# A change to a kernel

A Trainium2 kernel in Tile for eight cores. Each change is traced through the code before it is run; then its result is given, and at the end why.

## The inputs

From the reference program:

~~~python
D_MODEL = 2048
BATCH = 1
SEQ = 256
DEPTH = 1
GDN_HEADS = 16
GDN_HEAD_K = 128
GDN_HEAD_V = 128
GDN_CONV = 4
GDN_CHUNK = 64
QK_W = GDN_HEADS * GDN_HEAD_K
V_W = GDN_HEADS * GDN_HEAD_V
SC_WIDTH = 2048
SC_CONV = 3
D_FF = -(-8 * D_MODEL // (3 * 256)) * 256
EPS = 1e-6
IN_SIZES = (QK_W, QK_W, V_W, V_W, GDN_HEADS, GDN_HEADS, SC_WIDTH, SC_WIDTH, SC_WIDTH, D_MODEL, D_MODEL)
IN_WIDTH = sum(IN_SIZES)
kernel_name = "hybrid_gdn_shortconv_gated_merge"
_drawn_inputs = setup_float32
def setup_float32(seed: int = 0) -> dict:
    key = jax.random.key(0)
    ks = jax.random.split(key, 17)
    L = DEPTH
    nrm = lambda k, shape, fan_in: jax.random.normal(k, shape, jnp.float32) * (fan_in ** -0.5)
    gain = lambda k, shape: 1.0 + 0.02 * jax.random.normal(k, shape, jnp.float32)
    return {
        "x": jax.random.normal(ks[0], (BATCH, SEQ, D_MODEL), jnp.float32),
        "ln_mix_g": gain(ks[1], (L, D_MODEL)),
        "w_in": nrm(ks[2], (L, D_MODEL, IN_WIDTH), D_MODEL),
        "conv_qkv_w": nrm(ks[3], (L, GDN_CONV, 2 * QK_W + V_W), GDN_CONV),
        "A_log": jnp.log(jax.random.uniform(ks[4], (L, GDN_HEADS), jnp.float32, 1.0, 16.0)),
        "dt_bias": 0.1 * jax.random.normal(ks[5], (L, GDN_HEADS), jnp.float32),
        "gdn_norm_g": gain(ks[6], (L, GDN_HEAD_V)),
        "w_proj_a": nrm(ks[7], (L, V_W, D_MODEL), V_W),
        "conv_sc_w": nrm(ks[8], (L, SC_CONV, SC_WIDTH), SC_CONV),
        "w_proj_b": nrm(ks[9], (L, SC_WIDTH, D_MODEL), SC_WIDTH),
        "w_out": nrm(ks[10], (L, D_MODEL, D_MODEL), D_MODEL),
        "ln_ffn_g": gain(ks[11], (L, D_MODEL)),
        "w_gate": nrm(ks[12], (L, D_MODEL, D_FF), D_MODEL),
        "w_up": nrm(ks[13], (L, D_MODEL, D_FF), D_MODEL),
        "w_down": nrm(ks[14], (L, D_FF, D_MODEL), D_FF),
        "ln_final_g": gain(ks[15], (D_MODEL,)),
    }
def setup_float32(seed=0):
    import zlib
    import numpy as np
    out = dict(_drawn_inputs(seed))
    spreads = {}
    factors = {'dt_bias': 8.0, 'gdn_norm_g': 8.0, 'ln_ffn_g': 4.446, 'ln_final_g': 2.748}
    for name, (base, spread) in spreads.items():
        noise = np.random.default_rng([zlib.crc32(name.encode()), seed]).standard_normal(out[name].shape)
        drawn = base * np.exp(spread * noise) if base else spread * noise
        out[name] = __import__('jax').numpy.asarray(drawn.astype(out[name].dtype))
    for name, factor in factors.items():
        out[name] = (out[name] * factor).astype(out[name].dtype)
    return out
def setup_inputs():
    return {k: jnp.asarray(v).astype(jnp.bfloat16) for k, v in setup_float32(0).items()}
~~~

## The kernel

This version passes the check below. Parts that the changes do not touch are left out, as marked.

~~~python
import numpy as np
import ml_dtypes
import concourse.bass as bass
from concourse import mybir
AX = ("core_a", "core_b", "hbm")
BF = mybir.dt.bfloat16
F32 = mybir.dt.float32
AF = mybir.ActivationFunctionType
OP = mybir.AluOpType
AXX = mybir.AxisListType.X
D = 2048
KT = 16
EPS = 1e-6
GROUPS = [list(range(8))]
def input_shard_spec():
    col = (None, None, AX)
    return {
        "w_proj_a": col,
        "w_proj_b": col,
        "w_out": col,
        "w_gate": col,
        "w_up": col,
# ... lines 23 to 29 left out
def _consts():
    i = np.arange(128)
    cols = []
    cols.append((i[:, None] <= i[None, :]) * 1.0)
    low = lambda m: -1.0 * (
        (i[:, None] // (2 * m) == i[None, :] // (2 * m))
        & ((i[:, None] // m) % 2 == 1)
        & ((i[None, :] // m) % 2 == 0)
    )
    cols.append(low(1).T)
    for m in (2, 4, 8, 16, 32, 64):
        cols.append(low(m).reshape(128, 64 // m, 2, m)[:, :, 0, :].reshape(128, 64))
    return np.concatenate(cols, axis=1).astype(ml_dtypes.bfloat16)
def kernel(tc, ins, outs):
    nc = tc.nc
    out = outs[0]
    V, A, G, PE, SP = nc.vector, nc.scalar, nc.gpsimd, nc.tensor, nc.sync
    x = ins["x"][0]
    w_in = ins["w_in"][0]
    wa, wb, wo = ins["w_proj_a"][0], ins["w_proj_b"][0], ins["w_out"][0]
    wg, wu, wd = ins["w_gate"][0], ins["w_up"][0], ins["w_down"][0]
    cdram = nc.inline_tensor(_consts(), name="gdn_consts")
    import contextlib
    es = contextlib.ExitStack()
    with es, nc.allow_non_contiguous_dma(reason="small parameter loads"), nc.allow_low_precision(reason="bf16 operands"):
        per = es.enter_context(tc.sbuf_pool(name="per", bufs=1))
        wpool = es.enter_context(tc.sbuf_pool(name="w8", bufs=6))
        def P(shape, dt, name):
            return per.tile(shape, dt, name=name)
        wgu = P([128, KT, 1408], BF, "wgu")
        ex = [P([128, 8, 2, 128], BF, f"ex{i}") for i in range(6)]
        ob_all, oa_all, mg_all = ex[0:2], ex[2:4], ex[4:6]
        h_all = [P([128, 8, 256], BF, f"h_all{h}") for h in range(2)]
        s_all = [P([128, 8, 1 + h // 3 * 2], F32, f"s_all{h}") for h in range(4)]
        cst = P([128, 640], BF, "cst")
        idn = P([128, 2, 128], BF, "idn")
        negm_t = P([128, 128], F32, "negm")
        ident, ones, utri, negm, nm1T = idn[:, 0], idn[:, 1], cst[:, 0:128], negm_t[:], cst[:, 128:256]
        nmask = {m: cst[:, 256 + 64 * k:320 + 64 * k] for k, m in enumerate((2, 4, 8, 16, 32, 64))}
        xT_own = P([128, 2, 256], BF, "xT_own")
        vec = P([128, 49], F32, "vec")
        gmix, cw, csc, ng, gffn = vec[:, 0:16], vec[:, 16:40], vec[:, 40:46], vec[:, 46:47], vec[:, 47:49]
        gfin = P([128, 256], BF, "gfin")
        hT = [P([128, 2, 128], BF, f"hT{h}") for h in range(2)]
        tga = P([128, 2, 256], F32, "tga")
        tgb = P([128, 2, 256], F32, "tgb")
        hpay = [P([128, 256], BF, f"hpay{h}") for h in range(2)]
        mpay = [P([128, 2, 128], BF, f"mpay{h}") for h in range(2)]
        rbc = [P([128, 128], F32, f"rbc{h}") for h in range(2)]
        mhalf = P([128, 4], F32, "mhalf")
        phalf = P([128, 2, 2], F32, "phalf")
        warm = P([128, 128], BF, "warm")
        V.memset(warm[:], 0.0)
        G.memset(ident, 0.0)
        G.affine_select(out=ident, in_=ident, compare_op=OP.not_equal, fill=1.0, base=0, pattern=[[-1, 128]], channel_multiplier=1)
        V.memset(ones, 1.0)
        V.memset(mhalf[:], -0.5)
        V.memset(phalf[:], 0.5)
        stA = es.enter_context(contextlib.ExitStack())
        ccA = stA.enter_context(tc.collective(
            replica_groups=GROUPS,
            shared_outs=[t[:] for t in (*ex, *h_all, *s_all)],
            sems=16))
        semA = iter(ccA.sems)
        def rsqrt(dst, src, eps, scale=1.0):
            V.tensor_scalar(dst, src, scale, eps, OP.mult, OP.add)
            return G.tensor_tensor(dst, dst, mhalf[:, 0:dst.shape[1]], op=OP.pow)
        def dep(later, earlier, cls):
            tc.add_manual_dep(later.ins, earlier.ins.name,
                              mybir.DependencyInfo(cls, mybir.DependencyReason.DATA), reason="kernel order")
        def after(later, earlier):
            dep(later, earlier, mybir.DependencyClass.NoSync)
        stream = []
        def wdma(dst, src, ahead=5):
            i = SP.dma_start(out=dst, in_=src)
            if len(stream) >= ahead:
                dep(i, stream[-ahead], mybir.DependencyClass.Sync)
            if stream:
                after(i, stream[-1])
            stream.append(i)
            if 3 <= len(stream) < 9:
                dst, src = small.pop(0)
                after(SP.dma_start(out=dst, in_=src), i)
            return i
        def rms(dst, src):
            flat = src[:].rearrange("p r c -> p (r c)")
            i = V.tensor_scalar(flat, flat, 1.0, EPS, OP.mult, OP.add, accum_out=dst[:])
            G.tensor_tensor(dst[:], dst[:], mhalf[:, 0:1], op=OP.pow)
            return i
        def allgather(cc, sem, dst, src, pat):
            inc = cc.remote_dma_broadcast_einops(dst, src, remote_sem=sem, repeat=pat)
            cc.wait_inc(sem, inc, acquire=[dst])
        def send_part(cc, sem, dst, src, pat):
            return cc.remote_dma_broadcast_einops(dst, src, remote_sem=sem, repeat=pat)
        with contextlib.ExitStack() as early:
            ep = early.enter_context(tc.sbuf_pool(name="early", bufs=1))
            def E(shape, dt, name, tag=None):
                if tag:
                    return ep.tile(shape, dt, name=name, tag=tag, bufs=1)
                return ep.tile(shape, dt, name=name)
            def T2(shape, name):
                return ep.tile(shape, F32, name=name, tag="f2", bufs=4)
            def T1(shape, name):
                return ep.tile(shape, BF, name=name, tag="b1", bufs=3)
            xt = wpool.tile([128, 2, D], BF, name="xt", tag="w8")
            xnT = E([128, KT, 256], BF, "xnT")
            wab = E([128, KT, 32], BF, "wab")
            def load_x(eng, c):
                sl = slice(c * 512, (c + 1) * 512)
                return eng.dma_start(out=xt[:, :, sl], in_=x[:, sl].rearrange("(a p) f -> p a f", p=128))
            xi = [load_x(SP, c) for c in range(3)]
            for c in range(2):
                after(xi[c + 1], xi[c])
            vrowA = E([16, 128], BF, "vrowA")
            vrowB = E([9, 128], BF, "vrowB")
            cvr = E([4, 3, 256], BF, "cvr")
            alog = E([128, 2], BF, "alog")
            dtb = E([128, 2], BF, "dtb")
            A.dma_start(out=vrowA[:], in_=ins["ln_mix_g"][0].rearrange("(k p) -> k p", p=128))
            pid = nc.partition_id()
            small = [
                (cvr[:], ins["conv_qkv_w"][0].rearrange("t (s e) -> t s e", s=3)[:, :, bass.ds(pid * 256, 256)]),
                (vrowB[0:6, :], ins["conv_sc_w"][0].rearrange("t (h c) -> (t h) c", h=2)),
                (vrowB[6:7, :], ins["gdn_norm_g"][:, :]),
                (vrowB[7:9, :], ins["ln_ffn_g"][0].rearrange("(h c) -> h c", h=2)),
                (alog[:], ins["A_log"][0].partition_broadcast(128)),
                (dtb[:], ins["dt_bias"][0].partition_broadcast(128)),
            ]
            levels = (2, 4, 8, 16, 32, 64)
            Zn = {(m, a): E([128, 2, 128], BF, f"Zn{m}_{a}") for m in levels for a in range(2)}
            for m in levels:
                for a in range(2):
                    zero = G.memset(Zn[m, a][:], 0.0)
            def load_sq(src, name):
                t = wpool.tile([128, KT, 256], BF, name=name, tag="w8")
                for qd in range(4):
                    wdma(t[:, qd * 4:(qd + 1) * 4, :], src[qd * 512:(qd + 1) * 512, :].rearrange("(k p) c -> p k c", p=128))
                return t
            def load_in(off, name):
                return load_sq(w_in[:, bass.ds(pid * 256 + off, 256)], name)
            w_k = wpool.tile([128, KT, 256], BF, name="w_k", tag="w8")
            for qd in range(4):
                wdma(w_k[:, qd * 4:(qd + 1) * 4, :], w_in[qd * 512:(qd + 1) * 512, bass.ds(pid * 256 + 2048, 256)].rearrange("(k p) c -> p k c", p=128))
                if qd == 0:
                    after(stream[0], xi[2])
                if qd == 1:
                    after(load_x(SP, 3), stream[1])
            w_v = load_in(4096, "w_v")
            wdma(wab[:], w_in[:, 8192:8224].rearrange("(k p) c -> p k c", p=128))
            w_q = load_in(0, "w_q")
            wdma(cst[:], cdram[:, :])
            w_z = load_in(6144, "w_z")
            after(SP.dma_start(out=gfin[:], in_=ins["ln_final_g"][:].partition_broadcast(128)), stream[-1])
            w_ga = load_in(14368, "w_ga")
            w_c = load_in(8224 + 2048, "w_c")
            w_h = load_in(8224 + 4096, "w_h")
            w_b = load_in(8224, "w_b")
            w_gb = load_in(14368 + 2048, "w_gb")
            w_pa = load_sq(wa, "w_pa")
            w_pb = load_sq(wb, "w_pb")
            w_o = load_sq(wo, "w_o")
            wgu_parts = [(o, src, c0, wdt, k, kp)
                         for o, src, c0, wdt, kp in ((896, wg, 0, 256, 4), (1152, wu, 0, 256, 4), (0, wg, 256, 448, 2), (448, wu, 256, 448, 2))
                         for k in range(0, KT, kp)]
            def load_wgu(n, hold=None, ahead=3):
                for o, src, c0, wdt, k, kp in wgu_parts[:n]:
                    i = wdma(wgu[:, k:k + kp, o:o + wdt],
                             src[k * 128:(k + kp) * 128, c0:c0 + wdt].rearrange("(k p) c -> p k c", p=128), ahead)
                    if hold is not None:
                        dep(i, hold, mybir.DependencyClass.Sync)
                        hold = None
                del wgu_parts[:n]
            load_wgu(5)
            ps1 = early.enter_context(tc.psum_pool(name="psA", bufs=1))
            def proj_ps(name):
                return ps1.tile([128, 2, 256], F32, name=name, tag="proj", bufs=3)
            def big_ps(name, shape=(128, 4, 128), dt=F32):
                return ps1.tile(list(shape), dt, name=name, tag="big", bufs=3)
            def inv_ps(name, a, shape, dt=F32):
                return ps1.tile(list(shape), dt, name=name, tag=f"inv{a}", bufs=1)
            tsl = lambda a: slice(a * 128, (a + 1) * 128)
            A.preload_act_table_set("natural_log_exp_and_others")
            wps = proj_ps("wps")
            for i in range(21):
                PE.matmul(wps[:, 0, 0:128], warm[:], warm[:], start=True, stop=True)
            evacs, evacs_a = [], []
            seq = []
            def in_order(i):
                if seq:
                    after(i, seq[-1])
                seq[:] = [i]
                return i
            def transpose_x(c):
                for j in range(2):
                    if not j:
                        tp = big_ps("tpx", (128, 2, 256), BF)
                    elif c < 3:
                        tp = inv_ps("tpx", c % 2, (128, 2, 256), BF)
                    else:
                        tp = ps1.tile([128, 2, 256], BF, name="tpx", tag="proj", bufs=3)
                    k0 = c * 4 + j * 2
                    for k in range(2):
                        for a in range(2):
                            in_order(PE.transpose(tp[:, k, tsl(a)], xt[:, a, (k0 + k) * 128:(k0 + k + 1) * 128], ident))
                    if c == j == 0:
                        gps0 = big_ps("gps0", (128, 16), BF)
                        in_order(PE.transpose(gps0[:], vrowA[:], ident[0:16, 0:16]))
                        V.tensor_copy(gmix, gps0[:])
                    if j == 0:
                        evacs.append(V.tensor_tensor(xnT[:, k0:k0 + 2, :], tp[:], gmix[:, k0:k0 + 2].unsqueeze(2).to_broadcast([128, 2, 256]), OP.mult))
                    else:
                        for k in range(2):
                            ev_a = A.activation(xnT[:, k0 + k, :], tp[:, k, :], AF.Copy, scale=gmix[:, k0 + k:k0 + k + 1])
                        evacs_a.append(ev_a)
            kps = [proj_ps(f"kps{ct}")[:, 0, :] for ct in range(2)]
            def project_k(c):
                for k in range(4 * c, 4 * c + 4):
                    for ct in range(2):
                        in_order(PE.matmul(kps[ct], w_k[:, k, ct * 128:(ct + 1) * 128], xnT[:, k, :], start=(k == 0), stop=(k == KT - 1)))
            for c in range(3):
                transpose_x(c)
            project_k(0)
            project_k(1)
            transpose_x(3)
            xop = inv_ps("xop", 0, (128, 2, 256), BF)
            for ct in range(2):
                for a in range(2):
                    in_order(PE.transpose(xop[:, ct, tsl(a)], xt[:, a, bass.ds(pid * 256 + ct * 128, 128)], ident))
            project_k(2)
            project_k(3)
            ss = E([128, 2, 4], F32, "ss")
            rs = E([128, 2], F32, "rs")
            junkA = T1([128, 512], "junkA")
            junkV = T1([128, 512], "junkV")
            for c in range(4):
                sl = slice(c * 512, (c + 1) * 512)
                i = V.scalar_tensor_tensor(junkV[:], xt[:, 0, sl], 1.0, xt[:, 0, sl], OP.mult, OP.mult, accum_out=ss[:, 0, c:c + 1])
                ia = A.activation(junkA[:], xt[:, 1, sl], AF.Square, accum_out=ss[:, 1, c:c + 1])
                if c:
                    after(i, evacs[max(c, 2)])
                    after(ia, evacs_a[max(c, 2)])
            V.reduce_sum(rs[:], ss[:], axis=AXX)
            after(rsqrt(rs[:], rs[:], EPS, 1.0 / D), zero)
            after(A.activation(xT_own[:], xop[:], AF.Copy), ia)
            rb = E([128, 256], F32, "rb")
            rb2 = E([128, 256], F32, "rb2")
            def row_broadcast(dst, src, n):
                dgf = T2([128, n, 128], "dgf")
                dg = T1([128, 2, n, 128], "dg")
                for i in range(n):
                    V.tensor_scalar(dgf[:, i, :], ident, src[:, i:i + 1], None, OP.mult)
                V.tensor_copy(dg[:, 0], dgf[:])
                V.tensor_tensor(dg[:, 1], dgf[:], dg[:, 0], OP.subtract)
                rp = big_ps("rp", (128, n * 128))
                for i in range(2):
                    mm = PE.matmul(rp[:], ones, dg[:, i].rearrange("p n t -> p (n t)"), start=(i == 0), stop=(i == 1))
                A.activation(dst, rp[:], AF.Copy)
                return mm
            vps2 = [proj_ps("vps0")[:, 0, :]]
            def project_v(ct, k0=0, k1=KT):
                for k in range(k0, k1):
                    in_order(PE.matmul(vps2[ct], w_v[:, k, ct * 128:(ct + 1) * 128], xnT[:, k, :], start=(k == 0), stop=(k == KT - 1)))
            project_v(0, 0, 8)
            pst = big_ps("pst", (128, 40), BF)
            for s in range(3):
                for h in range(2):
                    i = s * 2 + h
                    in_order(PE.transpose(pst[:, i * 4:i * 4 + 4], cvr[:, s, h * 128:(h + 1) * 128], ident[0:4, 0:4]))
            in_order(PE.transpose(pst[:, 24:33], vrowB[:], ident[0:9, 0:9]))
            project_v(0, 8, 16)
            in_order(row_broadcast(rb[:], rs, 2))
            V.tensor_copy(vec[:, 16:49], pst[:, 0:33])
            V.tensor_scalar(ng, ng, float(np.sqrt(128.0)), None, OP.mult)
            gffn2 = E([128, 2], F32, "gffn2")
            V.tensor_scalar(gffn2[:], gffn, 0.5, None, OP.mult)
            A.activation(rb2[:], rb[:], AF.Square)
            rbb = rb[:].unsqueeze(1).to_broadcast([128, 2, 256])
            last_mm, mms = [], []
            def proj(w, name):
                ps = proj_ps(name)
                mms.clear()
                for ct in range(2):
                    for k in range(KT):
                        i = PE.matmul(ps[:, ct, :], w[:, k, ct * 128:(ct + 1) * 128], xnT[:, k, :], start=(k == 0), stop=(k == KT - 1))
                        mms.append(i)
                last_mm[:] = [i]
                return ps
            vps2.append(big_ps("vps1", (128, 256))[:])
            project_v(1)
            abps = big_ps("abps", (128, 2, 32))
            for a in range(2):
                for k in range(KT):
                    PE.matmul(abps[:, a, :], xnT[:, k, tsl(a)], wab[:, k, :], start=(k == 0), stop=(k == KT - 1))
            ab = E([128, 2, 2, 2], F32, "ab")
            abv = abps[:].rearrange("p a (j e) -> p a j e", j=2)[:, :, :, bass.ds(pid * 2, 2)]
            for a in range(2):
                V.tensor_scalar(ab[:, a], abv[:, a], rs[:, a:a + 1], None, OP.mult)
            b_, a_ = ab[:, :, 0, :], ab[:, :, 1, :]
            beta = E([128, 2, 2], F32, "beta")
            e0 = A.activation(beta[:], b_, AF.Exp, scale=-1.0)
            nega = E([128, 2], F32, "nega")
            after(A.activation(nega[:], alog[:], AF.Exp), e0)
# ... lines 332 to 334 left out
            y = E([128, 2, 2], F32, "y")
            V.tensor_tensor(y[:], a_, dtb[:].unsqueeze(1).to_broadcast([128, 2, 2]), OP.add)
            sp = E([128, 2, 2], F32, "sp")
            A.activation(sp[:], y[:], AF.Abs)
            A.activation(sp[:], sp[:], AF.Exp, scale=-1.0)
            A.activation(sp[:], sp[:], AF.Ln, bias=1.0)
            V.scalar_tensor_tensor(sp[:], y[:], 0.0, sp[:], OP.max, OP.add)
            gg = E([128, 2, 2], F32, "gg")
            V.tensor_tensor(gg[:], sp[:], nega[:].unsqueeze(1).to_broadcast([128, 2, 2]), OP.mult)
            ghi = E([128, 2, 2], BF, "ghi")
            glo = E([128, 2, 2], BF, "glo")
            V.tensor_copy(ghi[:], gg[:])
            split = V.tensor_tensor(glo[:], gg[:], ghi[:], OP.subtract)
            gbc = ep.tile([128, 2, 4, 128], BF, name="gbc", tag="f2", bufs=4)
            G.tensor_copy(gbc[:, 0], ghi[:].rearrange("p a h -> p (a h)").unsqueeze(2).to_broadcast([128, 4, 128]))
            G.tensor_copy(gbc[:, 1], glo[:].rearrange("p a h -> p (a h)").unsqueeze(2).to_broadcast([128, 4, 128]))
            gps = big_ps("gps", (128, 3, 2))
            for a in range(2):
                PE.matmul(gps[:, a, :], utri, ghi[:, a, :], start=True, stop=False)
                PE.matmul(gps[:, a, :], utri, glo[:, a, :], start=False, stop=True)
            PE.matmul(gps[:, 2, :], ones, ghi[:, 0, :], start=True, stop=False)
            PE.matmul(gps[:, 2, :], ones, glo[:, 0, :], start=False, stop=True)
            Gc = E([128, 3, 2], F32, "Gc")
            V.tensor_copy(Gc[:], gps[:])
            grow = big_ps("grow")
            for u in range(4):
                PE.matmul(grow[:, u, :], gbc[:, 0, u, :], utri, start=True, stop=False)
                PE.matmul(grow[:, u, :], gbc[:, 1, u, :], utri, start=False, stop=True)
            DT = E([128, 4, 128], F32, "DT")
            after(V.tensor_scalar(negm, utri, 1e30, -1e30, OP.mult, OP.add), split)
# ... lines 365 to 378 left out
            def evac_pre(ps, name):
                pre = ep.tile([128, 2, 259], BF, name=name + "_pre", tag="pre", bufs=3)
                G.memset(pre[:, :, 0:3], 0.0)
                for h in range(2):
                    V.tensor_tensor(pre[:, h, 3:], ps[h], rb[:], OP.mult)
                return pre
            def conv_silu(pre, s, name):
                acc = T2([128, 2, 256], name + "_acc")
                r = E([128, 2, 256], BF, name)
                for h in range(2):
                    c0 = (s * 2 + h) * 4
                    if s == 1:
                        V.tensor_scalar(acc[:, h, :], pre[:, h, 0:256], cw[:, c0:c0 + 1], None, OP.mult)
                    else:
                        A.activation(acc[:, h, :], pre[:, h, 0:256], AF.Copy, scale=cw[:, c0:c0 + 1])
                    for t in range(1, 4):
                        V.scalar_tensor_tensor(acc[:, h, :], pre[:, h, t:t + 256], cw[:, c0 + t:c0 + t + 1], acc[:, h, :], OP.mult, OP.add)
                    after(A.activation(r[:, h, :], acc[:, h, :], AF.Silu), tbl)
                return r
            kpre = evac_pre(kps, "k")
            vpre = evac_pre(vps2, "v")
            kT = conv_silu(kpre, 1, "kT")
            ksq = T1([128, 2, 256], "ksq")
            for h in range(2):
                A.activation(ksq[:, h, :], kT[:, h, :], AF.Square)
            KK = big_ps("KK")
            for h in range(2):
                for a in range(2):
                    PE.matmul(KK[:, a * 2 + h, :], kT[:, h, tsl(a)], kT[:, h, tsl(a)], start=True, stop=True)
            kss = big_ps("kss", (128, 2, 2))
            for u in range(4):
                a, h = u // 2, u % 2
                PE.matmul(kss[:, a, h:h + 1], ksq[:, h, tsl(a)], ones[:, 0:1], start=True, stop=True)
            nk2 = E([128, 2, 2], F32, "nk2")
            V.tensor_scalar(nk2[:], kss[:], EPS, None, OP.add)
            snk = E([128, 2, 2], F32, "snk")
            G.tensor_tensor(snk[:], nk2[:], phalf[:], op=OP.pow)
# ... lines 416 to 418 left out
            AT = E([128, 4, 128], BF, "AT", "s3")
            XX = [E([128, 2, 2, 128], BF, f"XX{a}", f"s{4 + a}") for a in range(2)]
            def bc2(m):
                return m.unsqueeze(1).to_broadcast([128, 2, 128])
            for a in range(2):
                for h in range(2):
                    u = a * 2 + h
                    V.scalar_tensor_tensor(AT[:, u, :], KK[:, u, :], c1[:, a, h:h + 1], DT[:, u, :], OP.mult, OP.mult)
                t1 = T1([128, 2, 128], f"t1_{a}")
                V.tensor_tensor(t1[:], AT[:, 2 * a:2 * a + 2, :], bc2(nm1T), OP.mult)
                V.tensor_tensor(XX[a][:, 1], t1[:], bc2(ident), OP.add)
                xp = inv_ps("xp0", a, (128, 2, 128))
                for h in range(2):
                    PE.matmul(xp[:, h, :], XX[a][:, 1, h, :], ident, start=True, stop=True)
                xx_copy = A.activation(XX[a][:, 0], xp[:], AF.Copy)
            def par(ap, m, odd):
                return ap.rearrange("p (b two m) -> p b two m", two=2, m=m)[:, :, odd, :]
            def par2(ap, m, odd):
                return ap.rearrange("p h (b two m) -> p h b two m", two=2, m=m)[:, :, :, odd, :]
            def cmp2(ap, m):
                return ap.rearrange("p h (b m) -> p h b m", m=m)
            zp_first = None
            for m in levels:
                for a in range(2):
                    zp = inv_ps("zp", a, (128, 2, 64))
                    for h in range(2):
                        i = PE.matmul(zp[:, h, :], AT[:, 2 * a + h, :], par(XX[a][:, 0, h, :], m, 0), start=True, stop=True)
                        zp_first = zp_first or i
                    mk = nmask[m].rearrange("p (b m) -> p b m", m=m).unsqueeze(1).to_broadcast([128, 2, 64 // m, m])
                    V.tensor_tensor(par2(Zn[m, a][:], m, 0), cmp2(zp[:], m), mk, OP.mult)
                    xp = inv_ps("xp", a, (128, 2, 2, 64))
                    if m < 64:
                        for h in range(2):
                            PE.matmul(xp[:, 0, h, :], XX[a][:, 1, h, :], par(Zn[m, a][:, h, :], m, 0), start=True, stop=True)
                    for h in range(2):
                        PE.matmul(xp[:, 1, h, :], Zn[m, a][:, h, :], par(XX[a][:, 1, h, :], m, 1), start=True, stop=True)
                    for w in ((0, 1) if m < 64 else (1,)):
                        dst = par2(XX[a][:, w], m, w)
                        V.tensor_tensor(dst, dst, cmp2(xp[:, w], m), OP.add)
            vT = conv_silu(vpre, 2, "vT")
            vtp = big_ps("vtp", (128, 8, 128), BF)
            for h in range(2):
                for a in range(2):
                    PE.transpose(vtp[:, 4 + a * 2 + h, :], kT[:, h, tsl(a)], ident)
            for h in range(2):
                for a in range(2):
                    PE.transpose(vtp[:, a * 2 + h, :], vT[:, h, tsl(a)], ident)
            vtok = E([128, 4, 128], BF, "vtok", "s0")
            kdec = E([128, 2, 128], BF, "kdec", "h0")
            kneg = E([128, 2, 128], BF, "kneg", "h1")
            for h in range(2):
                after(A.activation(kneg[:, h, :], vtp[:, 6 + h, :], AF.Copy, scale=neG[:, h:h + 1]), xx_copy)
                A.activation(kdec[:, h, :], vtp[:, 4 + h, :], AF.Copy, scale=kd[:, h:h + 1])
            for u in range(4):
                A.activation(vtok[:, u, :], vtp[:, u, :], AF.Copy, scale=snk[:, u // 2, u % 2:u % 2 + 1])
            qps = proj(w_q, "qps")
            qT = conv_silu(evac_pre([qps[:, h, :] for h in range(2)], "q"), 0, "qT")
            qsq = E([128, 2, 256], BF, "qsq", "s1")
            A.activation(qsq[:], qT[:], AF.Square, scale=float(np.sqrt(EPS * 128 * 128)))
            yp = inv_ps("yp", 0, (128, 2, 128))
            u0 = E([128, 2, 128], BF, "u0")
            u1 = E([128, 2, 128], BF, "u1")
            for h in range(2):
                PE.matmul(yp[:, h, :], XX[0][:, 1, h, :], vtok[:, h, :], start=True, stop=True)
            for h in range(2):
                V.tensor_scalar(u0[:, h, :], yp[:, h, :], c1[:, 0, h:h + 1], None, OP.mult)
            wps1 = inv_ps("wps1", 1, (128, 2, 128))
            for h in range(2):
                PE.matmul(wps1[:, h, :], kneg[:, h, :], XX[1][:, 1, h, :], start=True, stop=True)
            wT = E([128, 2, 128], BF, "wT")
            A.activation(wT[:], wps1[:], AF.Copy)
            sps = inv_ps("sps", 0, (128, 2, 128))
            for h in range(2):
                PE.matmul(sps[:, h, :], kdec[:, h, :], u0[:, h, :], start=True, stop=True)
            S = E([128, 2, 128], BF, "S")
            A.activation(S[:], sps[:], AF.Copy)
            yp1 = inv_ps("yp1", 1, (128, 2, 128))
            for h in range(2):
                PE.matmul(yp1[:, h, :], XX[1][:, 1, h, :], vtok[:, 2 + h, :], start=True, stop=False)
                PE.matmul(yp1[:, h, :], wT[:, h, :], S[:, h, :], start=False, stop=True)
            for h in range(2):
                V.tensor_scalar(u1[:, h, :], yp1[:, h, :], c1[:, 1, h:h + 1], None, OP.mult)
            zps = proj(w_z, "zps")
            zs = T2([128, 2, 256], "zs")
            A.activation(zs[:], zps[:], AF.Copy)
            G.tensor_tensor(zs[:], zs[:], rbb, op=OP.mult)
            after(A.activation(zs[:], zs[:], AF.Silu), tbl)
            A.activation(zs[:], zs[:], AF.Copy, scale=ng)
            gaps = proj(w_ga, "gaps")
            after(zp_first, mms[-3])
            A.activation(tga[:], gaps[:], AF.Copy)
            G.tensor_tensor(tga[:], tga[:], rbb, op=OP.mult)
            after(A.activation(tga[:], tga[:], AF.Tanh, scale=0.5), tbl)
            cps = proj(w_c, "cps")
            c_sb = E([128, 2, 256], F32, "c_sb", "xg")
            A.activation(c_sb[:], cps[:], AF.Copy)
            G.tensor_tensor(c_sb[:], c_sb[:], rb2[:].unsqueeze(1).to_broadcast([128, 2, 256]), op=OP.mult)
            KQ = big_ps("KQ")
            for u in range(4):
                a, h = u // 2, u % 2
                i = PE.matmul(KQ[:, u, :], kT[:, h, tsl(a)], qT[:, h, tsl(a)], start=True, stop=True)
                if u == 0:
                    after(i, last_mm[0])
# ... lines 522 to 524 left out
            V.tensor_tensor(qdT[:], qT[:, :, 128:256], eGrow[:], OP.mult)
            hps = proj(w_h, "hps")
            ypre = E([128, 2, 258], F32, "ypre")
            G.memset(ypre[:, :, 0:2], 0.0)
            V.tensor_tensor(ypre[:, :, 2:], hps[:], c_sb[:], OP.mult)
            yc = E([128, 2, 256], F32, "yc")
            for h in range(2):
                A.activation(yc[:, h, :], ypre[:, h, 0:256], AF.Copy, scale=csc[:, h:h + 1])
                for t in range(1, 3):
                    V.scalar_tensor_tensor(yc[:, h, :], ypre[:, h, t:t + 256], csc[:, 2 * t + h:2 * t + h + 1], yc[:, h, :], OP.mult, OP.add)
# ... lines 535 to 537 left out
            for a in range(2):
                oT = inv_ps(f"oT{a}", a, (128, 2, 128))
                for h in range(2):
                    if a == 0:
                        PE.matmul(oT[:, h, :], u0[:, h, :], atT[:, h, :], start=True, stop=True)
                    else:
                        PE.matmul(oT[:, h, :], S[:, h, :], qdT[:, h, :], start=True, stop=False)
                        PE.matmul(oT[:, h, :], u1[:, h, :], atT[:, 2 + h, :], start=False, stop=True)
                osq = T1([128, 2, 128], f"osq{a}")
                A.activation(osq[:], oT[:], AF.Square)
                oss = big_ps("oss", (128, 2))
                for h in range(2):
                    PE.matmul(oss[:, h:h + 1], qsq[:, h, tsl(a)], ones[:, 0:1], start=True, stop=False)
                    PE.matmul(oss[:, h:h + 1], osq[:, h, :], ones[:, 0:1], start=False, stop=True)
                ro = E([128, 2], F32, f"ro{a}")
                rsqrt(ro[:], oss[:], EPS * 128 * 128 * EPS)
                dro = T1([128, 2, 128], f"dro{a}")
                for h in range(2):
                    V.tensor_scalar(dro[:, h, :], ident, ro[:, h:h + 1], None, OP.mult)
                oz = T2([128, 2, 128], f"oz{a}")
                V.tensor_tensor(oz[:], oT[:], zs[:, :, tsl(a)], OP.mult)
                rop = inv_ps("rop", a, (128, 256))
                rop_mm[a] = PE.matmul(rop[:], ones, dro[:].rearrange("p h t -> p (h t)"), start=True, stop=True)
                oa_op = V.tensor_tensor(oa[a][:], rop[:].rearrange("p (h t) -> p h t", h=2), oz[:], OP.mult)
            bps = proj(w_b, "bps")
            ob = [E([128, 2, 128], BF, f"ob{h}") for h in range(2)]
            load_wgu(4, oa_op)
            trig = None
            for a in range(2):
                V.tensor_tensor(ob[a][:], bps[:, :, tsl(a)], yc[:, :, tsl(a)], OP.mult)
                for dst, src in ((oa_all, oa), (ob_all, ob)):
                    if a == 0 or dst is oa_all:
                        sem, inc = next(semA), []
                    inc.append(send_part(ccA, sem, dst[a][:], src[a][:], "R p j t -> S p R j t"))
                    if trig is not None:
                        after(ccA.last_trigger, trig)
                    trig = ccA.last_trigger
                    if a == 0:
                        ccA.wait_inc(sem, sum(inc), acquire=[dst[a][:]])
            ccA.wait_inc(sem, sum(inc), acquire=[oa_all[1][:], ob_all[1][:]])
            xg = E([128, 2, 256], F32, "xg", "xg")
            for ct in range(2):
                A.activation(xg[:, ct], xT_own[:, ct], AF.Copy, scale=gffn[:, ct:ct + 1])
            gbps = proj(w_gb, "gbps")
            after(rop_mm[0], mms[9])
            after(rop_mm[1], mms[26])
            V.tensor_tensor(tgb[:], gbps[:], rbb, OP.mult)
            after(A.activation(tgb[:], tgb[:], AF.Tanh, scale=0.5), tbl)
            def half(w, src, hf, name, evac, pieces=((0, 0, 128), (1, 0, 128)), hook=None):
                for ct, t0, t1 in pieces:
                    ps = (proj_ps if ct and not t0 else big_ps)(name)
                    ps = ps[:, 0, 0:t1 - t0]
                    for k in range(KT):
                        i = PE.matmul(ps, w[:, k, ct * 128:(ct + 1) * 128], src[hf][:, k // 2, k % 2, t0:t1], start=(k == 0), stop=(k == KT - 1))
                        if k == 0 and t0:
                            after(i, fence_h[0])
                        if hook and (ct, k) == (1, 5):
                            hook(i)
                    fence_h[:] = [i]
                    evac(ct, ps, slice(t0, t1))
            fence_h = []
            for hf in range(2):
                m1 = T2([128, 2, 128], f"m1_{hf}")
                tb = T2([128, 2, 128], f"tb{hf}")
                def evac_a(ct, ps, ts):
                    V.scalar_tensor_tensor(m1[:, ct], tga[:, ct, tsl(hf)], 1.0, ps, OP.add, OP.mult)
                def evac_b(ct, ps, ts):
                    gs = slice(hf * 128 + ts.start, hf * 128 + ts.stop)
                    V.scalar_tensor_tensor(tb[:, ct, ts], tgb[:, ct, gs], 1.0, ps, OP.add, OP.mult)
                    i = V.tensor_tensor(mpay[hf][:, ct, ts], m1[:, ct, ts], tb[:, ct, ts], OP.add)
                    if hf == 1:
                        inc.append(send_part(ccA, sem, mg_all[hf][:, :, ct, ts], mpay[hf][:, ct, ts], "R p t -> S p R t"))
# ... lines 610 to 617 left out
                else:
                    ccA.wait_inc(sem, sum(inc), acquire=[mg_all[hf][:]])
            hsqs, hold_h = [], []
            def send_ss(hf, behind=None):
                hs = big_ps("hs", (128, 1))
                for ct in range(2):
                    i = PE.matmul(hs[:], hsqs[hf][:, ct, :], ones[:, 0:1], start=(ct == 0), stop=(ct == 1))
                    if behind is not None:
                        after(i, behind)
                hss = E([128, 1], F32, f"hss{hf}")
                V.tensor_copy(hss[:], hs[:])
                allgather(ccA, next(semA), s_all[hf][:], hss[:], "R p f -> S p R f")
            for hf in range(2):
                hsq = E([128, 2, 128], BF, f"hsq{hf}", f"h{hf}")
                def evac_h(ct, ps, ts):
                    csl = slice(ct * 128, (ct + 1) * 128)
                    i = V.scalar_tensor_tensor(hpay[hf][:, csl], ps, gffn2[:, ct:ct + 1], xg[:, ct, tsl(hf)], OP.mult, OP.add)
                    V.scalar_tensor_tensor(hT[hf][:, ct], ps, 0.5, xT_own[:, ct, tsl(hf)], OP.mult, OP.add)
                    if hf == 0:
                        hold_h[:] = [i]
                        inc.append(send_part(ccA, sem, h_all[hf][:, :, csl], hpay[hf][:, csl], "R p f -> S p R f"))
                    A.activation(hsq[:, ct], hT[hf][:, ct], AF.Square, scale=float(D) ** -0.5)
                sem, inc = next(semA), []
                half(w_o, mg_all, hf, "ho", evac_h, hook=(lambda i: send_ss(0, i)) if hf else None)
                if hf == 0:
                    ccA.wait_inc(sem, sum(inc), acquire=[h_all[hf][:]])
                else:
                    allgather(ccA, sem, h_all[hf][:], hpay[hf][:], "R p f -> S p R f")
# ... lines 646 to 649 left out
            for q in range(3):
                t = wpool.tile([128, 2, 8, 256], BF, name=f"wd{q}", tag="w8")
# ... lines 652 to 667 left out
            def gate_up(hf, pr):
                hx = h_all[hf]
                py = pay[hf][pr] if pr < 2 else None
                def mm(ps, c0):
                    for k in range(KT):
                        i = PE.matmul(ps, wgu[:, k, c0:c0 + 128], hx[:, k // 2, (k % 2) * 128:(k % 2) * 128 + 128], start=(k == 0), stop=(k == KT - 1))
                        if k == 0 and block_end:
                            after(i, block_end[0])
                    block_end[:] = [i]
                    return i
                gp = ps1.tile([128, 4, 128], F32, name="gp", tag="proj", bufs=3)
# ... lines 679 to 722 left out
                if pr < 2:
                    ff_inc.append(send_part(ccA, ff_sem[0], ff[hf][pr][:], py[:], "R p j t -> S p R j t"))
                    if (pr, hf) == (1, 0):
                        ccA.wait_inc(ff_sem[0], sum(ff_inc), acquire=[t[:] for t in (ff[0][0], ff[1][0], ff[0][1])])
                elif hf == 0:
                    allgather(ccA, next(semA), ff[0][2][:, :, 0, :], pay4[0][:], "R p t -> S p R t")
                else:
                    ff_inc.append(send_part(ccA, ff_sem[0], ff[1][2][:, :, 1, :], pay5[:], "R p t -> S p R t"))
                    ff_inc.append(send_part(ccA, ff_sem[0], ff[1][2][:, :, 0, :], pay4[1][:], "R p t -> S p R t"))
                    ccA.wait_inc(ff_sem[0], sum(ff_inc), acquire=[ff[1][1][:], ff[1][2][:]])
                    for h, own in ((0, lo), (1, hi)):
                        for r, dst in ((0, lo), (1, hi)):
# ... lines 735 to 764 left out
            for hf in range(2):
# ... lines 766 to 768 left out
                for p, (c0, w) in enumerate((((0, 256),), ((0, 128), (128, 96), (224, 32)))[hf]):
# ... lines 770 to 773 left out
                    def square():
                        return A.activation(hj[:], dp, AF.Square, scale=float(D) ** -0.5, accum_out=os_[:, p:p + 1])
# ... lines 776 to 790 left out
                    inc.append(send_part(ccA, semo, oall[:, :, sl], opay[hf][:, sl], "R p f -> S p R f"))
                ccA.wait_inc(semo, sum(inc), acquire=[oall[:]])
                so = E([128, 1], F32, f"so{hf}")
                flat = sall[:].rearrange("p r c -> p (r c)")
# ... lines 795 to 810 left out
~~~

## The check

Each version is built for the chip and then run in the instruction-level simulator with its race detector on. The run must end, and the outputs must be finite and agree with the reference within bounds. A version can fail by a data race, a semaphore race, a deadlock, NaN or inf, wrong values, a read of memory that it has not written, or a refusal by the build. The simulator fills memory that was never written with NaN and refuses most reads of bytes that still belong to an earlier tile. Tile gives a tile its slot at its first write; tiles of one tag take their slots in the order in which the code first writes them, while other ready work may be reordered; a deadlock over slots is found when the kernel is built.

## Change 1, to the kernel above

~~~diff
--- before.py
+++ after.py
@@ -86,11 +86,6 @@
         V.memset(mhalf[:], -0.5)
         V.memset(phalf[:], 0.5)
         stA = es.enter_context(contextlib.ExitStack())
-        ccA = stA.enter_context(tc.collective(
-            replica_groups=GROUPS,
-            shared_outs=[t[:] for t in (*ex, *h_all, *s_all)],
-            sems=16))
-        semA = iter(ccA.sems)
         def rsqrt(dst, src, eps, scale=1.0):
             V.tensor_scalar(dst, src, scale, eps, OP.mult, OP.add)
             return G.tensor_tensor(dst, dst, mhalf[:, 0:dst.shape[1]], op=OP.pow)
@@ -131,12 +126,12 @@
                 return ep.tile(shape, F32, name=name, tag="f2", bufs=4)
             def T1(shape, name):
                 return ep.tile(shape, BF, name=name, tag="b1", bufs=3)
-            xt = wpool.tile([128, 2, D], BF, name="xt", tag="w8")
+            xt = wpool.tile([128, KT, 256], BF, name="xt", tag="w8")
             xnT = E([128, KT, 256], BF, "xnT")
             wab = E([128, KT, 32], BF, "wab")
             def load_x(eng, c):
                 sl = slice(c * 512, (c + 1) * 512)
-                return eng.dma_start(out=xt[:, :, sl], in_=x[:, sl].rearrange("(a p) f -> p a f", p=128))
+                return eng.dma_start_transpose(out=xt[:, 4 * c:4 * c + 4, :], in_=x[:, sl])
             xi = [load_x(SP, c) for c in range(3)]
             for c in range(2):
                 after(xi[c + 1], xi[c])
@@ -174,6 +169,11 @@
                     after(stream[0], xi[2])
                 if qd == 1:
                     after(load_x(SP, 3), stream[1])
+            ccA = stA.enter_context(tc.collective(
+                replica_groups=GROUPS,
+                shared_outs=[t[:] for t in (*ex, *h_all, *s_all)],
+                sems=16))
+            semA = iter(ccA.sems)
             w_v = load_in(4096, "w_v")
             wdma(wab[:], w_in[:, 8192:8224].rearrange("(k p) c -> p k c", p=128))
             w_q = load_in(0, "w_q")
@@ -219,58 +219,30 @@
                     after(i, seq[-1])
                 seq[:] = [i]
                 return i
-            def transpose_x(c):
-                for j in range(2):
-                    if not j:
-                        tp = big_ps("tpx", (128, 2, 256), BF)
-                    elif c < 3:
-                        tp = inv_ps("tpx", c % 2, (128, 2, 256), BF)
-                    else:
-                        tp = ps1.tile([128, 2, 256], BF, name="tpx", tag="proj", bufs=3)
-                    k0 = c * 4 + j * 2
-                    for k in range(2):
-                        for a in range(2):
-                            in_order(PE.transpose(tp[:, k, tsl(a)], xt[:, a, (k0 + k) * 128:(k0 + k + 1) * 128], ident))
-                    if c == j == 0:
-                        gps0 = big_ps("gps0", (128, 16), BF)
-                        in_order(PE.transpose(gps0[:], vrowA[:], ident[0:16, 0:16]))
-                        V.tensor_copy(gmix, gps0[:])
-                    if j == 0:
-                        evacs.append(V.tensor_tensor(xnT[:, k0:k0 + 2, :], tp[:], gmix[:, k0:k0 + 2].unsqueeze(2).to_broadcast([128, 2, 256]), OP.mult))
-                    else:
-                        for k in range(2):
-                            ev_a = A.activation(xnT[:, k0 + k, :], tp[:, k, :], AF.Copy, scale=gmix[:, k0 + k:k0 + k + 1])
-                        evacs_a.append(ev_a)
+            gps0 = big_ps("gps0", (128, 16), BF)
+            in_order(PE.transpose(gps0[:], vrowA[:], ident[0:16, 0:16]))
+            V.tensor_copy(gmix, gps0[:])
+            for i in range(24):
+                in_order(PE.matmul(wps[:, 0, 0:128], warm[:], warm[:], start=True, stop=True))
+            for k in range(KT):
+                V.tensor_scalar(xnT[:, k, :], xt[:, k, :], gmix[:, k:k + 1], None, OP.mult)
+            xsq = [ep.tile([128, 4, 256], BF, name=f"xsq{c}", tag="f2", bufs=4) for c in range(4)]
+            for c in range(4):
+                ia = A.activation(xsq[c][:], xt[:, 4 * c:4 * c + 4, :], AF.Square)
             kps = [proj_ps(f"kps{ct}")[:, 0, :] for ct in range(2)]
             def project_k(c):
                 for k in range(4 * c, 4 * c + 4):
                     for ct in range(2):
                         in_order(PE.matmul(kps[ct], w_k[:, k, ct * 128:(ct + 1) * 128], xnT[:, k, :], start=(k == 0), stop=(k == KT - 1)))
-            for c in range(3):
-                transpose_x(c)
-            project_k(0)
-            project_k(1)
-            transpose_x(3)
-            xop = inv_ps("xop", 0, (128, 2, 256), BF)
-            for ct in range(2):
-                for a in range(2):
-                    in_order(PE.transpose(xop[:, ct, tsl(a)], xt[:, a, bass.ds(pid * 256 + ct * 128, 128)], ident))
-            project_k(2)
-            project_k(3)
-            ss = E([128, 2, 4], F32, "ss")
+            for c in range(4):
+                project_k(c)
             rs = E([128, 2], F32, "rs")
-            junkA = T1([128, 512], "junkA")
-            junkV = T1([128, 512], "junkV")
-            for c in range(4):
-                sl = slice(c * 512, (c + 1) * 512)
-                i = V.scalar_tensor_tensor(junkV[:], xt[:, 0, sl], 1.0, xt[:, 0, sl], OP.mult, OP.mult, accum_out=ss[:, 0, c:c + 1])
-                ia = A.activation(junkA[:], xt[:, 1, sl], AF.Square, accum_out=ss[:, 1, c:c + 1])
-                if c:
-                    after(i, evacs[max(c, 2)])
-                    after(ia, evacs_a[max(c, 2)])
-            V.reduce_sum(rs[:], ss[:], axis=AXX)
-            after(rsqrt(rs[:], rs[:], EPS, 1.0 / D), zero)
-            after(A.activation(xT_own[:], xop[:], AF.Copy), ia)
+            ssp = inv_ps("ssp", 0, (128, 2))
+            for a in range(2):
+                for k in range(KT):
+                    in_order(PE.matmul(ssp[:, a:a + 1], xsq[k // 4][:, k % 4, tsl(a)], ones[:, 0:1], start=(k == 0), stop=(k == KT - 1)))
+            after(rsqrt(rs[:], ssp[:], EPS, 1.0 / D), zero)
+            V.tensor_copy(xT_own[:], xt[:, bass.ds(pid * 2, 2), :])
             rb = E([128, 256], F32, "rb")
             rb2 = E([128, 256], F32, "rb2")
             def row_broadcast(dst, src, n):
~~~

### Trace

1. The hunks in order.
   - Hunk 1 removes the opening of `ccA` and `semA` near the top.
   - Hunk 2 gives `xt` the shape [128, KT, 256] under tag "w8". It makes `load_x` an SP `dma_start_transpose` of `x[:, sl]` into `xt[:, 4c:4c+4, :]`.
   - Hunk 3 opens `ccA` after the `w_k` loop, with the same `shared_outs` and `sems=16`.
   - Hunk 4 removes `transpose_x`, `xop`, `ss`, `junkA` and `junkV`. It adds 24 warm matmuls, 16 vector multiplies into `xnT`, four `xsq` tiles (tag "f2"), `ssp` (tag "inv0"), and a vector copy into `xT_own` at `bass.ds(pid * 2, 2)`.

2. Is the new load legal? The input is bf16, the destination is SBUF and the issuer is SP. The Trainium skill's DMA page asks for HWDGE, a 2-byte dtype, a partition dim that is a multiple of 16, and 32-byte alignment. Each chunk is 256 rows by 512 columns and 128 destination partitions are written. Chunk c starts at byte 4c*512 within `xt`, a multiple of 32. There is no accumulate and no cast. These conditions hold.

3. Which layout results? The source chunk [256, 512] transposed is [512, 256]. Over a [128, 4, 256] destination that reads as `xt[p, 4c+j, t] = x[t, 512c + 128j + p]`. The element count agrees: 512*256 = 128*4*256 = 131072. The exact block order of the builder's three-dimensional form is not printed; the natural order is the one given here, and the consumers use it. For k = 0 the vector multiply takes channels 0 to 127, for k = 7 channels 896 to 1023, for k = 15 channels 1920 to 2047. `gmix[:, k:k+1]` holds `ln_mix_g[128k+p]`, because `vrowA` is (k p) rows and is transposed. So `xnT[:, k, :]` has the same meaning as before.

4. Can the transposes corrupt each other, or meet remote writes? All four are issued from SP, which is one stream, so the two-stream corruption does not arise. The ordinary weight DMAs beside them need nothing. The remaining danger is a transpose in flight with remote writes, which the Trainium skill's hang page describes as needing a cycle of cores, each transposing while it both sends and receives. Chunk 3 is traced in the `qd == 1` trip; `ccA` is opened after `qd == 3`. Every transpose therefore precedes the collective in program order, and Tile serialises transposes against remote sends. A peer's early signal may arrive, but a core's own sends follow its transposes, so the cycle does not close.

5. Does moving `ccA` leave a name unbound or a wait unmet? The first uses of `semA` and `ccA` are in the `oa`/`ob` sends, far below. `allgather` and `send_part` take `cc` as an argument. `stA` is still entered before `early`. The shared tiles were created above, and nothing between the old and new place writes `ex`, `h_all` or `s_all`. The count of semaphores and the order of `next(semA)` are unchanged. The close of `stA` is in left-out lines or at the end of `es`; the printed lines show no conflict.

6. Slots of "w8": `xt` is 16*256*2 = 8192 bytes, as before (2*2048*2). The order is `xt, w_k, w_v, w_q, w_z, w_ga`, then `w_c` takes slot 0 after the last read of `xt`. Those reads are the 16 multiplies, the four squares and the `xT_own` copy. None of them depends on `w_c` or a later DMA, so SP's wait ends.

7. Slots of "f2": `xsq` is 4*256*2 = 2048 bytes, equal to a T2 tile of 2*256*4. Four tiles fill four slots. Next in code order is `dgf`, which needs `xsq[0]` released. Its readers are the `ssp` matmuls for a = 0 and a = 1 with k = 0 to 3. They wait on `project_k(3)`, hence `w_k` and `xnT`, and on the squares; none waits on `dgf`. `row_broadcast` itself needs `rs`, which follows `ssp`. No cycle.

8. PSUM "proj", three buffers: `wps`, `kps0`, `kps1`. `vps0` is the fourth and takes the slot of `wps`. `wps` has no reader, and its last accessor is the 24th new warm matmul, chained before `project_k(0)`. `project_v(0, 0, 8)` is later on PE, so the slot is free by then. The warm loop writes columns 0 to 127 with start and stop each time, from `warm`, which is set to zero.

9. "big" and "inv0": `gps0` is read by the copy to `gmix` and released. `pst`, `rp` and `vps1` follow, three live at most as needed. `ssp` takes inv0 first; its only reader is the vector op in `rsqrt`. The next inv0 tile is `xp0` for a = 0, much later.

10. Do the two `ssp` groups disturb each other? They share one bank and all quadrants, in columns 0 and 1. Column 0 runs k = 0 to 15 and stops; then column 1 starts. The PSUM page says `first_mm` clears bits, not data, so column 0 keeps its finished sum. `in_order` keeps the groups apart.

11. Values of `rs`: `ssp[t, a]` is the sum over p and k of the square, since `xsq[k // 4][:, k % 4, tsl(a)]` is stationary and `ones[:, 0:1]` moves. For k = 5 that is `xsq[1][:, 1]`, channels 640 to 767, matching `xt[:, 4:8]`. `rsqrt` multiplies by 1/2048, adds EPS and takes the power -0.5, on [128, 2] with `mhalf[:, 0:2]`. GpSimd touches only SBUF. Rounding squares to bf16 gives up to 2^-9 relative error per term, averaged over 2048 positive terms, which is negligible.

12. `xT_own`: a core's channels are `pid*256 + ct*128 + p`, so tiles `2*pid + ct`. For pid 7 that is 14 and 15, inside KT. The copy is bf16 SBUF to SBUF on VectorE, which already takes a `pid` offset in `abv`. The later `xg` and `hT` uses see the same layout.

13. Removed names: `evacs` and `evacs_a` stay as empty lists with no printed reader; `ev_a` and `xop` have none. `ia` and `zero` are defined. The next reader of "b1" is `dg`, whose slots are now free. `AF.Square` was already used under the same preloaded set.

14. No fault was found. The riskiest access is the transposing load into `xt`, closed on channel order by `xt[:, 4 * c:4 * c + 4, :]` with `x[:, sl]`, and against remote writes by the later opening of `ccA`. The residual doubt is the builder's treatment of the three-dimensional transpose and of the later collective. The forecast is a pass.

Verdict before the run: it passes the check (chance of passing: 77 in 100).

### Result

The version passed the check.

## Why change 1 passed

A near version deadlocked:

~~~text
concourse.bass_interp.DeadlockException: Deadlock detected!
Tile w_h_230 (needed by I-231, InstDMACopy from kernel.py::104) is waiting for a slot of tag 'w8' of pool 'w8' (bufs=6); all of that tag's slots are held by w_c_225, w_ga_220, w_q_208, w_v_198, w_z_214, xt_146.
If the tiles on a line above must be live at the same time, raise bufs= for their tag or give some of them another tag.
Core 0, ins I-232, InstDMACopy from kernel.py::104 deadlocked waiting for instruction I-231, InstDMACopy from kernel.py::104 to start in instruction I-232
[cut]
~~~

From that version to this one:

~~~diff
--- before.py
+++ after.py
@@ -87,9 +87,4 @@
         V.memset(phalf[:], 0.5)
         stA = es.enter_context(contextlib.ExitStack())
-        ccA = stA.enter_context(tc.collective(
-            replica_groups=GROUPS,
-            shared_outs=[t[:] for t in (*ex, *h_all, *s_all)],
-            sems=16))
-        semA = iter(ccA.sems)
         def rsqrt(dst, src, eps, scale=1.0):
             V.tensor_scalar(dst, src, scale, eps, OP.mult, OP.add)
@@ -133,5 +128,4 @@
                 return ep.tile(shape, BF, name=name, tag="b1", bufs=3)
             xt = wpool.tile([128, KT, 256], BF, name="xt", tag="w8")
-            xsq = wpool.tile([128, KT, 256], BF, name="xsq", tag="w8")
             xnT = E([128, KT, 256], BF, "xnT")
             wab = E([128, KT, 32], BF, "wab")
@@ -176,4 +170,9 @@
                 if qd == 1:
                     after(load_x(SP, 3), stream[1])
+            ccA = stA.enter_context(tc.collective(
+                replica_groups=GROUPS,
+                shared_outs=[t[:] for t in (*ex, *h_all, *s_all)],
+                sems=16))
+            semA = iter(ccA.sems)
             w_v = load_in(4096, "w_v")
             wdma(wab[:], w_in[:, 8192:8224].rearrange("(k p) c -> p k c", p=128))
@@ -228,6 +227,7 @@
             for k in range(KT):
                 V.tensor_scalar(xnT[:, k, :], xt[:, k, :], gmix[:, k:k + 1], None, OP.mult)
+            xsq = [ep.tile([128, 4, 256], BF, name=f"xsq{c}", tag="f2", bufs=4) for c in range(4)]
             for c in range(4):
-                ia = A.activation(xsq[:, 4 * c:4 * c + 4, :], xt[:, 4 * c:4 * c + 4, :], AF.Square)
+                ia = A.activation(xsq[c][:], xt[:, 4 * c:4 * c + 4, :], AF.Square)
             kps = [proj_ps(f"kps{ct}")[:, 0, :] for ct in range(2)]
             def project_k(c):
@@ -241,5 +241,5 @@
             for a in range(2):
                 for k in range(KT):
-                    in_order(PE.matmul(ssp[:, a:a + 1], xsq[:, k, tsl(a)], ones[:, 0:1], start=(k == 0), stop=(k == KT - 1)))
+                    in_order(PE.matmul(ssp[:, a:a + 1], xsq[k // 4][:, k % 4, tsl(a)], ones[:, 0:1], start=(k == 0), stop=(k == KT - 1)))
             after(rsqrt(rs[:], ssp[:], EPS, 1.0 / D), zero)
             V.tensor_copy(xT_own[:], xt[:, bass.ds(pid * 2, 2), :])
~~~

The change could most easily have broken on the slots of tag `w8`. `xt` can be released only after the squares, `A.activation(xsq[c][:], xt[:, 4 * c:4 * c + 4, :], AF.Square)`, have read it, so the target of those squares must not queue behind the weights. The line that keeps this right is `xsq = [ep.tile([128, 4, 256], BF, name=f"xsq{c}", tag="f2", bufs=4) for c in range(4)]`. The four tiles are the first of `f2` to be written and fill its four slots.

In the near version `xsq` had tag `w8`. The rule, from the check's description, is that a tile gets its slot at its first write, and that tiles of one tag are first written in code order. The squares stand after every `load_in` and `load_sq` call, so `xsq` came behind `w_h` although its `tile()` call stood next to that of `xt`.

The message lists `xt` among the six holders and `w_h` as waiting; `xsq` and `w_k` hold nothing. So `w_h` needed a slot, `xt` still waited for its squares, and these needed a slot that came after `w_h`. The diff also moves the opening of `ccA`, but no tile in its `shared_outs` has tag `w8`. The weights held there likely waited in turn on PE work behind the `xsq` reads. That build gave no program.

The trace in hindsight. Steps 6 and 7 decided it: no read of `xt` waits on `w_c` or a later `w8` tile, and the four `xsq` tiles fit `f2` (4*256*2 = 2048 bytes, four slots) before `dgf`. One figure is false: step 11 gives 2^-9 for the rounding of a square, but bf16 keeps 8 significant bits, so the bound is 2^-8; its conclusion stands. Step 4 is incomplete: the hang page also gives a cycle of SEngines, which likewise needs a core that sends while it transposes.

Step 6's "`w_c` takes slot 0" is a guess. In the near run `w_c` held a slot while `xt` still held its own, so there it had the slot of `w_k`; which of the two frees first here is not printed. Step 3 assumed the block order of the transpose, and step 9 passed over left-out lines when naming `xp0` as the next `inv0` tile.

The pass settles the transposed layout in the simulator. Transposes beside remote writes on a chip: not run.

To carry over. When a scratch tile is given the tag of a prefetch stream, place it by its first write in the code, and check that no earlier-written tile of the tag needs a slot whose release depends on that scratch.
